# A change to a kernel

A Trainium2 kernel in raw Bass. Each change is traced through the code before it is run; then its result is given, and at the end why.

## The inputs

From the reference program:

~~~python
D_MODEL = 1024
BATCH = 1
SEQ = 256
DEPTH = 1
GRID_W = 64
CTX_LEN = 256
EPS = 1e-6
MLSTM_HEADS = 4
MLSTM_DH = 128
MLSTM_W = MLSTM_HEADS * MLSTM_DH
MLSTM_GATES = 2 * 2 * MLSTM_HEADS
MLSTM_CHUNK = 128
ATTN_Q_HEADS = 8
ATTN_KV_HEADS = 2
ATTN_GROUP = ATTN_Q_HEADS // ATTN_KV_HEADS
ATTN_DH = 64
ATTN_Q_W = ATTN_Q_HEADS * ATTN_DH
ATTN_KV_W = ATTN_KV_HEADS * ATTN_DH
WINDOW = 128
ATTN_BLOCK = 128
ROPE_BASE = 10000.0
ROPE_AXIS_FREQS = ATTN_DH // 4
N_BRANCH = 2
IN_SIZES = (MLSTM_W, MLSTM_W, MLSTM_W, MLSTM_W, MLSTM_GATES,
            ATTN_Q_W, ATTN_KV_W, ATTN_KV_W, N_BRANCH * D_MODEL)
D_IN = 4 * MLSTM_W + MLSTM_GATES + ATTN_Q_W + 2 * ATTN_KV_W + N_BRANCH * D_MODEL
PEER_HEADS = 8
PEER_N_KEYS = 128
PEER_N_EXPERTS = PEER_N_KEYS * PEER_N_KEYS
PEER_KEY_DIM = 256
PEER_HALF = PEER_KEY_DIM // 2
PEER_TOPK = 16
PEER_BLOCK = 128
D_MIX = D_MODEL
D_FOURIER = D_MIX // 4
FOURIER_GROUPS = 4
D_FG = D_FOURIER // FOURIER_GROUPS
HEAD_DIM = 64
CONV_WIDTH = 3
def setup_inputs(seed=0):
    out = dict(first_inputs(seed))
    for name, value in second_inputs(seed + 1).items():
        if name != "x":
            out[name + "_2"] = value
    return out
def setup_inputs(seed=0):
    import zlib
    import numpy as np
    out = dict(_drawn_inputs(seed))
    spreads = {}
    factors = {'mlstm_norm_g': 3.467,
     'attn_q_norm_g': 8.0,
     'attn_k_norm_g': 8.0,
     'attn_sink': 8.0,
     'norm1_2': 3.029,
     'norm2_2': 3.413,
     'rpb_2': 8.0,
     'b_rg_2': 64.0,
     'b_re_2': 8.0}
    for name, (base, spread) in spreads.items():
        noise = np.random.default_rng([zlib.crc32(name.encode()), seed]).standard_normal(out[name].shape)
        drawn = base * np.exp(spread * noise) if base else spread * noise
        out[name] = __import__('jax').numpy.asarray(drawn.astype(out[name].dtype))
    for name, factor in factors.items():
        out[name] = (out[name] * factor).astype(out[name].dtype)
    return out
~~~

## The kernel

This version passes the check below. Parts that the changes do not touch are left out, as marked.

~~~python
from contextlib import ExitStack
import numpy as np
import concourse.bass as bass
from concourse import mybir
F32 = mybir.dt.float32
F32R = mybir.dt.float32r
U32 = mybir.dt.uint32
ALU = mybir.AluOpType
ACT = mybir.ActivationFunctionType
X = mybir.AxisListType.X
P = 128
D = 1024
KD = D // P
T = 256
# ... lines 15 to 18 left out
SLAB = 4096
SLOTS = 4
# ... lines 21 to 30 left out
GROUP = 8
# ... lines 32 to 34 left out
QUAD = 4
ROOM = 32
QUADS = NE // QUAD
MAX_ROUNDS = T // ROOM
Q_SLABS = 12
ADA_SLABS = 6 * D // 512
ADA_FIRST = 4
# ... lines 42 to 54 stand in the diff
N_SLABS = S_MOE + QUADS * Q_SLABS
# ... lines 56 to 72 left out
for _name, _w in (("b_gates", 16), ("g_mlstm", 512), ("g_q", DH), ("g_k", DH), ("sink", AH),
                  ("b_router", NG + NE)):
    ROWS[_name] = (_n, _w)
# ... lines 76 to 82 stand in the diff
        def sb(name, n, dt=F32):
            return ctx.enter_context(nc.sbuf_tensor(name, [P, n], dt))
        def sem(name):
            return ctx.enter_context(nc.semaphore(name))
# ... lines 87 to 96 left out
        big, o_big = placed("big", 20080)
        scratch = sb("scratch", 4096)
        xT = sb("xT", KD * T)
        hT, o_hT = placed("hT", KD * T)
        hcT, o_hcT = placed("hcT", KD * T)
# ... lines 102 to 104 left out
        conds = sb("conds", KD * 2 * ROOM)
# ... lines 106 to 109 left out
        small = sb("small", 640)
        pick = sb("pick", 3 * T)
        ps = ctx.enter_context(nc.psum_tensor("ps", [P, 8 * 512], F32))
        def bank(b, n=512, at=0):
            return ps[:, b * 512 + at:b * 512 + at + n]
        def const(name):
            o, w = CONSTS[name]
            return cst[:, o:o + w]
        def colv(name):
            o, w = COLS[name]
            return col[:, o:o + w]
# ... lines 121 to 123 left out
        def at(t, o, n):
            return t[:, o:o + n]
# ... lines 126 to 136 left out
        sigO = at(big, 6160, 1024)
        gat = at(big, 7184, 64)
        aqN = at(big, 7248, 1024)
# ... lines 140 to 152 left out
        probsT = [at(big, 19052, 512), at(big, 19564, 512)]
# ... lines 154 to 161 left out
        sigG = scratch
# ... lines 163 to 165 left out
        R0 = HALF_E1 * T + 2048
        top1 = at(big, R0, 256)
        idx1 = at(big, R0 + 256, 256)
# ... lines 169 to 176 stand in the diff
        h_lo = over("h_lo", KD * T, o_hT)
        w_hi = [over(f"w_hi{i}", CHUNK, o_big + 4 * (16384 + i * CHUNK)) for i in range(2)]
# ... lines 179 to 239 left out
        mod_filled = sem("mod_filled")
        mod_stored = sem("mod_stored")
# ... lines 242 to 247 left out
        bank_filled = sem("bank_filled")
        bank_emptied = sem("bank_emptied")
# ... lines 250 to 262 left out
        kT_stored = sem("kT_stored")
# ... lines 264 to 270 left out
        num_used = sem("num_used")
# ... lines 272 to 304 left out
        h_hi_ready = sem("h_hi_ready")
# ... lines 306 to 311 stand in the diff
        gelu_ready = sem("gelu_ready")
# ... lines 313 to 321 left out
        adarow_stored = sem("adarow_stored")
# ... lines 323 to 342 left out
        dve_step = sem("dve_step")
# ... lines 344 to 352 stand in the diff
            def load(n, slot, value):
                if value is not None:
# ... lines 355 to 374 left out
# ... lines 375 to 391 stand in the diff
                with pool.Fori(0, groups // 2) as g:
                    for s in range(2):
                        pool.wait_ge(oh1_ready, g * 2 + (half * groups + s + 1))
                        o1 = oh1[s].rearrange("p (m e) -> p m e", m=GROUP)
                        nc.gpsimd.tensor_tensor(
                            o1, o1, pick[:, bass.ds(g * (2 * GROUP) + (s * GROUP + 2 * T), GROUP)].unsqueeze(2)
                            .broadcast_to([P, GROUP, HALF_E1]), ALU.mult).then_inc(ohw_ready, 1)
        @block.scalar
        def _(act):
# ... lines 401 to 405 left out
            act.dma_start(conds[:, :], cond).then_inc(cond_loaded, 16)
            for dst, src in ((cst, consts), (col, cols), (row, rows), (xT, x_t), (hcT, ctx_t)):
# ... lines 408 to 416 stand in the diff
                act.wait_ge(norm_inv, i + 1)
# ... lines 418 to 423 left out
            unit = [0]
            def empty(dst, func=ACT.Copy, scale=1.0, src=None):
# ... lines 426 to 432 stand in the diff
            for c in range(4):
                empty(kN[:, c * 512:(c + 1) * 512], scale=KEY_SCALE)
            for c in range(4):
                empty(vA[:, c, :, 0:P], src=lambda b: bank(b).rearrange("p (h v) -> p h v", h=HEADS))
            for c in range(4):
                u = unit[0]
                unit[0] += 1
                act.wait_ge(bank_filled, u + 1)
                nc.scalar.activation(gat[:, c * 16:(c + 1) * 16], bank(u % 8, 16), ACT.Copy)
                nc.scalar.activation(akN[:, c * P:(c + 1) * P], bank(u % 8, P, 16), ACT.Copy)
                nc.scalar.activation(avN[:, c * P:(c + 1) * P], bank(u % 8, P, 16 + P),
# ... lines 444 to 455 stand in the diff
            step(nc.scalar.activation(soft, soft, ACT.Exp, scale=-1.0))
            nc.scalar.activation(soft, soft, ACT.Ln, bias=1.0).then_inc(soft_ready, 1)
            for c in range(2):
                act.wait_ge(kT_filled, c + 1)
# ... lines 460 to 473 stand in the diff
# ... lines 474 to 476 left out
                nc.scalar.activation(pair[n % 2], bank(1 + n % 2), ACT.Copy).then_inc(smatT_stored, 1)
            act.wait_ge(hms_ready, 1)
# ... lines 479 to 484 stand in the diff
# ... lines 485 to 488 left out
            def attention(blk):
# ... lines 490 to 507 left out
                for u in range(first, first + UNITS):
# ... lines 509 to 516 stand in the diff
# ... lines 517 to 522 left out
            nc.scalar.activation(h_hi[:, :], hT[:, :], ACT.Copy).then_inc(h_hi_ready, 1)
            for c in range(8):
                empty(qTr[:, c * 512:(c + 1) * 512])
            for t in range(NT):
                for b in range(4):
                    act.wait_ge(rscores_filled, t * 4 + b + 1)
# ... lines 529 to 535 stand in the diff
                nc.scalar.activation(w_hi[q % 2][:, :], slab[n % SLOTS][:, (q % 4) * CHUNK:(q % 4 + 1) * CHUNK],
# ... lines 537 to 546 stand in the diff
                        nc.scalar.activation(gate[:, bass.ds(i * (16 * T) + p * 512, 512)] if not isinstance(i, int)
                                             else gate[:, i * 16 * T + p * 512:i * 16 * T + (p + 1) * 512],
                                             bank(p % 4), ACT.Gelu_apprx_tanh).then_inc(gelu_ready, 1)
# ... lines 550 to 557 stand in the diff
                def weight_high(q, i=0):
                    o = (q - q0) * T
                    src = gate[:, bass.ds(i * (16 * T) + o, T)] if not isinstance(i, int) else \
# ... lines 561 to 568 stand in the diff
                        high(q0 + j, i)
                        weight_high(q0 + j, i)
# ... lines 571 to 577 left out
            for t in range(NT):
                nc.scalar.activation(choice[t][:, 256:384], choice[t][:, 256:384], ACT.Exp).then_inc(texp_ready, 1)
            pview = pick.rearrange("p (i m) -> p i m", i=3)
            for t in range(NT):
# ... lines 582 to 587 stand in the diff
            weights_high(1)
            act.wait_ge(peer_half, 2)
            for dst, src in ((bias2, rpb), (wf, w_four), (wr, w_router)):
                act.dma_start(dst, src).then_inc(small2_loaded, 16)
# ... lines 592 to 636 left out
        def _(pe):
            def weights(n, i=None):
                v = 16 * (n // SLOTS + 1)
                pe.wait_ge(slab_loaded[n % SLOTS], v if i is None else i * 16 + v)
                return slab[n % SLOTS]
# ... lines 642 to 644 left out
            def mm(*a, signal=None, **kw):
                ins = nc.tensor.matmul(*a, **kw)
                if signal is not None:
                    ins.then_inc(signal, 1)
                elif spent[0]:
                    ins.then_inc(slab_used, 1)
                    spent[0] = False
            def slab_done():
                assert not spent[0]
                spent[0] = True
            def chain(dst, pairs, signal=None):
                for k, (a, b) in enumerate(pairs):
                    last = k == len(pairs) - 1
# ... lines 658 to 679 stand in the diff
                sq = scratch[:, (i % 2) * 2048:(i % 2) * 2048 + 2048]
# ... lines 681 to 684 left out
            unit = [0]
            def fill(parts, after=None):
                u = unit[0]
                unit[0] += 1
# ... lines 689 to 695 stand in the diff
                return [(w[:, k, j * P:(j + 1) * P], h[:, k * T:(k + 1) * T]) for k in range(KD)]
            def k_view(n, width=512):
                return weights(n)[:, 0:KD * width].rearrange("p (k n) -> p k n", k=KD)
            pe.wait_ge(norm_done, 2 * KD)
            tiles = ((hcT, 0), (hcT, 1), (hT, 0), (hT, 1))
            for s, width in ((S_K, 512), (S_V, 512), (S_GKV, 272)):
# ... lines 702 to 704 left out
                slab_done()
            w = k_view(S_Q)
# ... lines 707 to 723 stand in the diff
                nc.tensor.matmul(bank(0, 16, 16 * d), const(f"tri{d}"), lf[:, 16 * d:16 * d + 16],
# ... lines 725 to 731 left out
            for n in range(8):
                pe.wait_ge(diag_ready, n + 1)
# ... lines 734 to 743 stand in the diff
# ... lines 744 to 747 left out
            for n in range(6):
# ... lines 749 to 753 left out
                for h in range(HEADS):
# ... lines 755 to 763 stand in the diff
# ... lines 764 to 770 left out
                else:
                    pe.wait_ge(num_used, n)
# ... lines 773 to 777 left out
                for h in range(HEADS):
                    ins = nc.tensor.matmul(ps[:, 6 * 512 + h * 256:6 * 512 + h * 256 + 129],
# ... lines 780 to 790 stand in the diff
                         for pr in (2 * n, 2 * n + 1) for t in range(NT)])
            for n, k in enumerate((kR, kSw)):
                turn(2 + n, [k[:, c * P:(c + 1) * P] for c in (2, 3, 0, 1)])
            def attention(blk):
                first = blk * UNITS
                def keys(h):
                    if blk == 0:
                        kv, base = h // 4, h % 2
# ... lines 799 to 822 left out
                def apply(u):
# ... lines 824 to 827 left out
                    chain(bank(4 + u % 2, P), [(probsT[u % 2][:, c * P:(c + 1) * P], values(c, h))
                                               for c in range(4)], head_filled)
# ... lines 830 to 845 stand in the diff
# ... lines 846 to 874 left out
            pe.wait_ge(bank_emptied, unit[0])
# ... lines 876 to 886 left out
            def open_sums():
                for b in range(4):
                    mm(bank(4 + b), ones, zeros512, start=True, stop=True)
# ... lines 890 to 907 stand in the diff
                        for k in range(KD):
                            hk = slice(k * T, (k + 1) * T)
                            wl, hh = split_product(dst, q, k * P, h_hi[:, hk], h_lo[:, hk], k == 0)
                            mm(dst, wl, hh, start=False, stop=k == KD - 1, signal=chunk_used if k == KD - 1 else None)
# ... lines 912 to 920 stand in the diff
# ... lines 921 to 925 left out
                def gates(g, s, half=half):
                    n = g * 2 + (half * groups + s)
                    pe.wait_ge(ohw_ready, n + 1)
                    pe.wait_ge(oh2_ready, n + 1)
                    if not (isinstance(g, int) and half == 0):
                        pe.wait_ge(weight_ready, n - 1)
                    for m in range(GROUP):
                        n2 = min(2, GROUP - m) * HALF_E1
                        mm(bank(s, n2, m * HALF_E1), oh2[s][:, m * P:(m + 1) * P],
                           oh1[s][:, m * HALF_E1:m * HALF_E1 + n2], start=True, stop=True,
# ... lines 936 to 949 stand in the diff
                            wl, gh = split_product(dst, q, c * P, g_hi[q % 2][:, :], g_lo[q % 2][:, :], False,
                                                   skip_group_check=True)
                            mm(dst, wl, gh, start=False, stop=True, skip_group_check=True,
                               signal=chunk_used if c == KD - 1 else None)
# ... lines 954 to 1076 left out
        def _(dve):
# ... lines 1078 to 1084 left out
            def squares(i, src):
                sq = scratch[:, (i % 2) * 2048:(i % 2) * 2048 + 2048]
                V.tensor_tensor(sq, src[:, :], src[:, :], ALU.mult).then_inc(norm_sq, 1)
            def norm(i, src, dst, g, scale):
# ... lines 1089 to 1098 left out
                for k in range(KD):
                    V.scalar_tensor_tensor(out=dst[:, k * T:(k + 1) * T], in0=src[:, k * T:(k + 1) * T],
                                           scalar=gain[:, k:k + 1], in1=rstd[:, :], op0=ALU.mult,
                                           op1=ALU.mult).then_inc(norm_scaled if scale is not None else norm_done, 1)
# ... lines 1103 to 1112 stand in the diff
            dve.wait_ge(mod_stored, ADA_FIRST)
# ... lines 1114 to 1126 left out
            dve.wait_ge(bank_emptied, 12)
# ... lines 1128 to 1138 left out
            V.tensor_tensor(lf, lf, soft, ALU.subtract).then_inc(lf_ready, 1)
# ... lines 1140 to 1145 left out
            def place_diag(n):
                if n >= 2:
                    dve.wait_ge(rrow_filled, n - 1)
# ... lines 1149 to 1155 stand in the diff
                    place_diag(n + 1)
# ... lines 1157 to 1159 left out
                if p >= 2:
# ... lines 1161 to 1168 stand in the diff
            ex = lambda q: exin[:, 8 * q:8 * q + 8].rearrange("p (d h) -> p d h", d=2)
# ... lines 1170 to 1207 left out
            for n in range(6):
# ... lines 1209 to 1213 left out
                src, dst = (state[0][d], state[0][d]) if p < 2 else (state[0][d], state[1][d])
# ... lines 1215 to 1217 left out
                else:
                    V.tensor_tensor(t1, ps4(4), bc(new), ALU.mult).then_inc(cloc_used, 1)
# ... lines 1220 to 1227 stand in the diff
                p, d = n // 2, n % 2
# ... lines 1229 to 1231 left out
            for n in range(4):
# ... lines 1233 to 1236 left out
                V.tensor_tensor(t1, t1, ps4(6), ALU.add).then_inc(num_used, 1)
                dve.wait_ge(num_used, n + 1)
# ... lines 1239 to 1255 left out
            step(V.tensor_scalar(rs8, rs8, 1.0 / P, EPS, ALU.mult, ALU.add))
# ... lines 1257 to 1262 stand in the diff
            step(V.tensor_scalar(rq, rq, 1.0 / DH, EPS, ALU.mult, ALU.add))
# ... lines 1264 to 1268 left out
            dve.wait_ge(bank_emptied, 18)
            V.tensor_tensor(hN, hN, sigO, ALU.mult).then_inc(m_ready, 1)
# ... lines 1271 to 1291 left out
            def attention(blk, dst):
# ... lines 1293 to 1308 left out
                def store_turned(u):
# ... lines 1310 to 1312 left out
                    V.tensor_copy(probsT[u % 2], bank(2 + u % 2)).then_inc(probsT_stored, 1)
# ... lines 1314 to 1325 left out
                for u in range(first, first + UNITS):
                    if u + 1 < first + UNITS:
                        logits(u + 1)
# ... lines 1329 to 1337 stand in the diff
            for b in range(4):
# ... lines 1339 to 1343 left out
            def residual(block_, part, base, src=0):
                for j in range(KD):
                    if src == 0:
                        dve.wait_ge(y_filled, base + 1 + j // 4)
# ... lines 1348 to 1377 left out
            def look_up(t):
# ... lines 1379 to 1391 left out
                V.tensor_tensor(cv, tv, tv[:, :, 0:1].broadcast_to([P, RH, TOPK]), ALU.subtract).then_inc(top_ready, 1)
                dve.wait_ge(top_ready, t + 1)
            dve.wait_ge(h_hi_ready, 1)
            dve.wait_ge(bank_filled, UNITS_B1 + UNITS_Q)
            V.tensor_tensor(h_lo[:, :], hT[:, :], h_hi[:, :].bitcast(F32), ALU.subtract).then_inc(h_lo_ready, 1)
            for t in range(NT):
                dve.wait_ge(rscores_stored, 4 * (t + 1))
# ... lines 1399 to 1404 stand in the diff
                step(V.tensor_reduce(zsum[:, 0:RH], cv, X, ALU.add))
# ... lines 1406 to 1410 left out
            groups = T // GROUP
            gview = gate.rearrange("p (e m) -> p m e", m=T)
            for half in range(2):
# ... lines 1414 to 1420 stand in the diff
                        dve.wait_ge(gate_filled, n - 1)
                    o = g * (2 * GROUP) + s * GROUP
                    V.tensor_tensor(oh1[s].rearrange("p (m e) -> p m e", m=GROUP),
                                    iota[:, half * HALF_E1:(half + 1) * HALF_E1].unsqueeze(1)
                                    .broadcast_to([P, GROUP, HALF_E1]),
                                    pick[:, bass.ds(o, GROUP)].unsqueeze(2).broadcast_to([P, GROUP, HALF_E1]),
                                    ALU.is_equal).then_inc(oh1_ready, 1)
                    V.tensor_tensor(oh2[s].rearrange("p (m e) -> p m e", m=GROUP),
                                    iota.unsqueeze(1).broadcast_to([P, GROUP, P]),
                                    pick[:, bass.ds(o + T, GROUP)].unsqueeze(2).broadcast_to([P, GROUP, P]),
                                    ALU.is_equal).then_inc(oh2_ready, 1)
                def weigh(g, s, half=half):
                    n = g * 2 + (half * groups + s)
                    dve.wait_ge(gate_filled, n + 1)
                    w = gview[:, bass.ds(g * (2 * GROUP) + s * GROUP, GROUP), :]
                    V.tensor_tensor(w, bank(s).rearrange("p (m e) -> p m e", m=GROUP), w, ALU.mult).then_inc(weight_ready, 1)
# ... lines 1437 to 1452 stand in the diff
            dve.wait_ge(peer_half, 2)
# ... lines 1454 to 1464 left out
            dve.wait_ge(bank_emptied, UNITS_B1 + UNITS_Q + UNITS_B2)
# ... lines 1466 to 1590 left out
def kernel(**inputs):
# ... lines 1592 to 1596 left out
    slabs = np.zeros((N_SLABS, P, SLAB), np.float32)
# ... lines 1598 to 1618 left out
# ... lines 1619 to 1627 stand in the diff
# ... lines 1628 to 1630 left out
    for q in range(QUADS):
        es = slice(q * QUAD, (q + 1) * QUAD)
        s0 = S_MOE + q * Q_SLABS
# ... lines 1634 to 1666 left out
    args = [nc.dram_tensor(k, v.shape, mybir.dt.from_np(v.dtype), kind="ExternalInput").ap() for k, v in arrays.items()]
    args.append(nc.dram_tensor("out", (P, KD * T), F32, kind="ExternalOutput").ap())
# ... lines 1669 to 1672 left out
~~~

## The check

Each version is built for the chip and then run in the instruction-level simulator with its race detector on. The run must end, and the outputs must be finite and agree with the reference within bounds. A version can fail by a data race, a semaphore race, a deadlock, NaN or inf, wrong values, a read of memory that it has not written, or a refusal by the build. The simulator fills memory that was never written with NaN and refuses most reads of bytes that still belong to an earlier tile.

## Change 1, to the kernel above

~~~diff
--- before.py
+++ after.py
@@ -42,13 +42,14 @@
 S_ADA = 0
 S_K, S_V, S_GKV, S_Q, S_AQ, S_O, S_MG = (ADA_FIRST + i for i in range(7))
 S_ADA2 = S_MG + 4
-S_BM = S_ADA2 + 2 * ADA_SLABS - ADA_FIRST
+S_BM = S_ADA2 + ADA_SLABS - ADA_FIRST
 S_BA = S_BM + 1
 S_OUT = S_BA + 1
 S_QUERY = S_OUT + 2
 S_PEER = S_QUERY + 4
 HALF_SLABS = HALF_E1 // 4
-S_K2 = S_PEER + 4 * HALF_SLABS
+S_ADA3 = S_PEER + HALF_SLABS
+S_K2 = S_PEER + 4 * HALF_SLABS + ADA_SLABS
 S_V2, S_Q2, S_FH2, S_G2 = (S_K2 + i for i in range(1, 5))
 S_OUT2 = S_G2 + 1
 S_MOE = S_OUT2 + 2
@@ -76,7 +77,13 @@
     _n += _w
 N_ROW = _n
 def ada_slab(n):
-    return S_ADA + n if n < ADA_FIRST else S_ADA2 + n - ADA_FIRST
+    if n < ADA_FIRST:
+        return S_ADA + n
+    return S_ADA2 + n - ADA_FIRST if n < ADA_SLABS else S_ADA3 + n - ADA_SLABS
+CHUNKS = 4 * HALF_SLABS
+GP_CHUNKS = CHUNKS - 16
+def chunk_slab(q):
+    return S_PEER + q // 4 + (ADA_SLABS if q >= CHUNKS else 0)
 def two_block_kernel(nc, w_stream, cond, x_t, ctx_t, ctx2_t, consts, cols, rows, sub_keys, rpb,
                      w_four, w_router, out):
     with ExitStack() as ctx:
@@ -169,8 +176,9 @@
         top2 = at(big, R0 + 512, 128)
         pos = at(big, R0 + 640, 128)
         posa = at(big, R0 + 768, 128)
-        choice = [at(conds, 0, 384), at(small, 0, 384)]
-        zsum = at(conds, 384, 16)
+        choice = [at(big, R0 + 1024, 384), at(small, 0, 384)]
+        zsum = at(big, R0 + 1408, 16)
+        ada_rows2 = at(scratch, 3072, 512)
         gate = at(big, 0, HALF_E1 * T)
         CHUNK = 1024
         h_hi = over("h_hi", KD * T, o_hcT)
@@ -306,6 +314,7 @@
         h_lo_ready = sem("h_lo_ready")
         hi_ready = sem("hi_ready")
         lo_ready = sem("lo_ready")
+        lo_ready_gp = sem("lo_ready_gp")
         ghi_ready = sem("ghi_ready")
         glo_ready = sem("glo_ready")
         chunk_used = sem("chunk_used")
@@ -344,9 +353,11 @@
         act_step = sem("act_step")
         pool_step = sem("pool_step")
         block = ctx.enter_context(nc.Block())
-        CHUNKS = 4 * HALF_SLABS
         UNITS_B1 = 4 + 4 + 4 + 2 + 2 + 2 + 8
+        UNITS_RING = 4 + 4 + 4 + 2
         UNITS_Q = 8
+        def unit_bank(u):
+            return 6 + u % 2 if UNITS_RING <= u < UNITS_B1 else u % 8
         UNITS_B2 = 14
         @block.sync
         def _(sp):
@@ -375,17 +386,17 @@
             with sp.If(n_rounds > 1):
                 with sp.Fori(1, n_rounds) as r:
                     expert_round(r)
-        def low_part(engine, ops, q, i):
-            n = S_PEER + q // 4
+        def low_part(engine, ops, q, i, signal):
+            n = chunk_slab(q)
             o = (q % 4) * CHUNK
             engine.wait_ge(hi_ready, i * 16 + (q + 1))
             ops.tensor_tensor(slab_lo[n % SLOTS][:, o:o + CHUNK], slab[n % SLOTS][:, o:o + CHUNK],
-                              w_hi[q % 2][:, :].bitcast(F32), ALU.subtract).then_inc(lo_ready, 1)
+                              w_hi[q % 2][:, :].bitcast(F32), ALU.subtract).then_inc(signal, 1)
         @block.gpsimd
         def _(pool):
-            with pool.Fori(0, CHUNKS // 16) as i:
+            with pool.Fori(0, CHUNKS // 16 - 1) as i:
                 for j in range(16):
-                    low_part(pool, nc.gpsimd, j, i)
+                    low_part(pool, nc.gpsimd, j, i, lo_ready_gp)
             pool.wait_ge(pick_ready, NT)
             groups = T // GROUP
             for half in range(2):
@@ -408,9 +419,9 @@
                 act.dma_start(dst[:, :], src).then_inc(inputs_loaded, 16)
             act.wait_ge(cond_loaded, 16)
             nc.scalar.activation(conds[:, :], conds[:, :], ACT.Silu).then_inc(cond_ready, 1)
-            def ada_row(n, buf):
+            def ada_row(n, buf, b=6):
                 act.wait_ge(adarow_filled, n + 1)
-                nc.scalar.activation(buf, bank(6), ACT.Copy).then_inc(adarow_stored, 1)
+                nc.scalar.activation(buf, bank(b), ACT.Copy).then_inc(adarow_stored, 1)
             for n in range(ADA_FIRST):
                 ada_row(n, big[:, 0:512])
             def norm(i, dst, shift):
@@ -426,7 +437,8 @@
                 u = unit[0]
                 unit[0] += 1
                 act.wait_ge(bank_filled, u + 1)
-                nc.scalar.activation(dst, bank(u % 8) if src is None else src(u % 8), func,
+                b = unit_bank(u)
+                nc.scalar.activation(dst, bank(b) if src is None else src(b), func,
                                      scale=scale).then_inc(bank_emptied, 1)
             norm(0, hT, lambda k: modc(0, 0, k, 0))
             norm(1, hcT, lambda k: modc(0, 0, k, 1))
@@ -444,12 +456,6 @@
                                      ACT.Copy).then_inc(bank_emptied, 1)
             for c in range(2):
                 empty(qT[:, c * 512:(c + 1) * 512])
-            for c in range(2):
-                empty(aqN[:, c * 512:(c + 1) * 512])
-            for c in range(2):
-                empty(sigO[:, c * 512:(c + 1) * 512], ACT.Sigmoid)
-            for c in range(8):
-                empty(sigG[:, c * 512:(c + 1) * 512], ACT.Sigmoid)
             soft = small[:, 64:96]
             act.wait_ge(gates_biased, 1)
             step(nc.scalar.activation(soft, small[:, 32:64], ACT.Abs))
@@ -460,14 +466,19 @@
                 nc.scalar.activation(
                     kTl.rearrange("p (h t) -> p h t", h=HEADS)[:, :, c * P:(c + 1) * P],
                     bank(6 + c).rearrange("p (h t) -> p h t", h=HEADS), ACT.Copy).then_inc(kT_stored, 1)
-            for n in range(ADA_FIRST, ADA_FIRST + 4):
-                ada_row(n, probsT[0])
+            for c in range(2):
+                empty(aqN[:, c * 512:(c + 1) * 512])
+            for c in range(2):
+                empty(sigO[:, c * 512:(c + 1) * 512], ACT.Sigmoid)
+            def merge_gates(c):
+                empty(sigG[:, c * 512:(c + 1) * 512], ACT.Sigmoid)
+            merge_gates(0)
             act.wait_ge(exps_in, 1)
             nc.scalar.activation(small[:, 400:504], small[:, 296:400], ACT.Exp).then_inc(exps_out, 1)
             act.wait_ge(decay_in, 4)
             nc.scalar.activation(decay[:, :], decay[:, :], ACT.Exp).then_inc(decay_out, 1)
-            for n in range(ADA_FIRST + 4, ADA_SLABS):
-                ada_row(n, probsT[0])
+            for c in range(1, 4):
+                merge_gates(c)
             for n in range(4):
                 act.wait_ge(smatT_filled, n + 1)
                 if n >= 2:
@@ -479,6 +490,8 @@
             nc.scalar.activation(small[:, 512:520], small[:, 512:520], ACT.Sqrt).then_inc(hrstd_ready, 1)
             act.wait_ge(qkms_ready, 1)
             nc.scalar.activation(small[:, 520:544], small[:, 520:544], ACT.Sqrt).then_inc(qkrstd_ready, 1)
+            for c in range(4, 8):
+                merge_gates(c)
             def turned(n, dst):
                 act.wait_ge(turn_filled, n + 1)
                 nc.scalar.activation(dst, bank(n % 8), ACT.Copy).then_inc(turn_stored, 1)
@@ -509,8 +522,8 @@
                     softmax(u)
                     if u + 2 < first + UNITS:
                         scale(u + 2)
-                    if blk == 0 and u < ADA_SLABS:
-                        ada_row(ADA_SLABS + u, hcT[:, 0:512])
+                    if blk == 0 and u % 2 == 0:
+                        ada_row(ADA_FIRST + u // 2, hcT[:, 0:512])
             attention(0)
             for n in range(2):
                 turned(4 + n, mT[:, n * 512:(n + 1) * 512])
@@ -529,7 +542,7 @@
                     nc.scalar.activation(sc[t][:, b * 512:(b + 1) * 512], bank(4 * t + b),
                                          ACT.Copy).then_inc(rscores_stored, 1)
             def high(q, i=0):
-                n = S_PEER + q // 4
+                n = chunk_slab(q)
                 act.wait_ge(slab_loaded[n % SLOTS], i * 16 + 16 * (n // SLOTS + 1))
                 if not (isinstance(i, int) and q < 2):
                     act.wait_ge(chunk_used, i * 16 + (q - 1))
@@ -537,10 +550,11 @@
                                      ACT.Copy).then_inc(hi_ready, 1)
             def activations(half):
                 q0 = 2 * half * CHUNKS
-                def turn_(i):
+                def turn_(i, stop=18):
                     for p in range(8):
-                        high(q0 + 2 * p + 2, i)
-                        high(q0 + 2 * p + 3, i)
+                        if 2 * p + 2 < stop:
+                            high(q0 + 2 * p + 2, i)
+                            high(q0 + 2 * p + 3, i)
                         act.wait_ge(chunk_used, i * 16 + (q0 + 2 * p + 2))
                         if half:
                             act.wait_ge(peer_half, half)
@@ -550,8 +564,10 @@
                 if half == 0:
                     high(0)
                     high(1)
-                with act.Fori(0, CHUNKS // 16) as i:
+                with act.Fori(0, CHUNKS // 16 - (half == 0)) as i:
                     turn_(i)
+                if half == 0:
+                    turn_(CHUNKS // 16 - 1, 16)
             def weights_high(half):
                 q0 = (2 * half + 1) * CHUNKS
                 act.wait_ge(weight_ready, (half + 1) * (T // GROUP))
@@ -561,8 +577,10 @@
                         gate[:, i * 16 * T + o:i * 16 * T + o + T]
                     act.wait_ge(chunk_used, i * 16 + (q - 1))
                     nc.scalar.activation(g_hi[q % 2][:, :], src, ACT.Copy).then_inc(ghi_ready, 1)
-                weight_high(q0)
-                weight_high(q0 + 1)
+                for j in range(2):
+                    if half == 0:
+                        high(q0 + j)
+                    weight_high(q0 + j)
                 last = CHUNKS // 16 - 1
                 with act.Fori(0, last) as i:
                     for j in range(2, 18):
@@ -582,6 +600,9 @@
                 act.wait_ge(choiceT_filled, t + 1)
                 nc.scalar.activation(pview[:, :, t * P:(t + 1) * P], bank(t, 384).rearrange("p (i m) -> p i m", i=3),
                                      ACT.Copy).then_inc(pick_ready, 1)
+            with act.Fori(0, ADA_SLABS // SLOTS) as i:
+                for j in range(SLOTS):
+                    ada_row(i * SLOTS + (ADA_SLABS + j), ada_rows2, 2)
             weights_high(0)
             activations(1)
             act.dma_start(hcT[:, :], ctx2_t).then_inc(ctx2_loaded, 16)
@@ -658,22 +679,24 @@
                     mm(dst, a, b, start=k == 0, stop=last, signal=signal if last else None)
             pe.wait_ge(cond_ready, 1)
             cnd = conds.rearrange("p (k m c) -> p k m c", k=KD, m=2)
-            def ada(n, buf):
-                w = weights(ada_slab(n)).rearrange("p (k n) -> p k n", k=KD)
+            def ada_rows(w, m, b=6):
+                w = w.rearrange("p (k n) -> p k n", k=KD)
                 for k in range(KD):
                     j = k % 4
-                    mm(ps[32 * j:32 * j + 32, 6 * 512:7 * 512], cnd[:, k, n // ADA_SLABS, :], w[:, k, :],
+                    mm(ps[32 * j:32 * j + 32, b * 512:(b + 1) * 512], cnd[:, k, m, :], w[:, k, :],
                        start=k < 4, stop=k >= 4, signal=adarow_filled if k == KD - 1 else None)
                 slab_done()
+            def ada_turn(n, buf, b=7):
                 pe.wait_ge(adarow_stored, n + 1)
-                if n:
+                if not isinstance(n, int) or n:
                     pe.wait_ge(mod_stored, n)
                 for j in range(4):
-                    mm(bank(7, 2, 2 * j), buf[:, j * P:(j + 1) * P], const("pairs"), start=True, stop=True,
+                    mm(bank(b, 2, 2 * j), buf[:, j * P:(j + 1) * P], const("pairs"), start=True, stop=True,
                        signal=mod_filled if j == 3 else None)
             pe.wait_ge(inputs_loaded, 16 * 5)
             for n in range(ADA_FIRST):
-                ada(n, big[:, 0:512])
+                ada_rows(weights(ada_slab(n)), 0)
+                ada_turn(n, big[:, 0:512])
             pe.wait_ge(mod_stored, ADA_FIRST)
             def norm(i):
                 b = 6 + i % 2
@@ -689,7 +712,7 @@
                 if u >= 8:
                     pe.wait_ge(bank_emptied, u - 7)
                 for i, (o, n, pairs) in enumerate(parts):
-                    chain(bank(u % 8, n, o), pairs, bank_filled if i == len(parts) - 1 else None)
+                    chain(bank(unit_bank(u), n, o), pairs, bank_filled if i == len(parts) - 1 else None)
             def by_token(h, t, w, n):
                 return [(0, n, [(h[:, k * T + t * P:k * T + (t + 1) * P], w[:, k, 0:n]) for k in range(KD)])]
             def by_feature(h, w, j):
@@ -707,17 +730,33 @@
             for j in range(0, 4, 2):
                 fill([(0, T, by_feature(hT, w, j)), (T, T, by_feature(hT, w, j + 1))])
             slab_done()
+            pe.wait_ge(bank_emptied, unit[0])
+            spare = []
             for s in (S_AQ, S_O):
-                w = k_view(s)
                 for t in range(NT):
-                    fill(by_token(hT, t, w, 512))
-                slab_done()
+                    for o in range(0, 512, T):
+                        spare.append((s, o, lambda w, t=t, o=o: [(hT[:, k * T + t * P:k * T + (t + 1) * P],
+                                                                  w[:, k, o:o + T]) for k in range(KD)]))
             for s in range(S_MG, S_MG + 4):
-                w = k_view(s)
-                for j in range(0, 4, 2):
-                    fill([(0, T, by_feature(hT, w, j)), (T, T, by_feature(hT, w, j + 1))])
-                slab_done()
-            pe.wait_ge(bank_emptied, unit[0])
+                for j in range(4):
+                    spare.append((s, (j % 2) * T, lambda w, j=j: by_feature(hT, w, j)))
+            spare_at = [0]
+            def fill_spare(count):
+                for _ in range(count):
+                    s, o, pairs = spare[spare_at[0]]
+                    last_of_slab = spare_at[0] % 4 == 3
+                    spare_at[0] += 1
+                    u = unit[0]
+                    if o == 0:
+                        if u < UNITS_RING + 2:
+                            pe.wait_ge(kT_stored, u - UNITS_RING + 1)
+                        else:
+                            pe.wait_ge(bank_emptied, u - 1)
+                    else:
+                        unit[0] += 1
+                    chain(bank(unit_bank(u), T, o), pairs(k_view(s)), bank_filled if o else None)
+                    if last_of_slab:
+                        slab_done()
             pe.wait_ge(lf_ready, 1)
             lf = small[:, 96:128]
             for d in range(2):
@@ -734,10 +773,8 @@
                 if n >= 2:
                     pe.wait_ge(rrow_used, n - 1)
                 nc.tensor.matmul(bank(1 + n % 2), ones, pair[n % 2], start=True, stop=True).then_inc(rrow_filled, 1)
-                if n == 0:
-                    pe.wait_ge(kT_stored, 2)
-                if n % 2:
-                    ada(ADA_FIRST + n // 2, probsT[0])
+                fill_spare(1)
+            fill_spare(2)
             for c in range(2):
                 pe.wait_ge(kT_stored, c + 1)
                 for h in range(HEADS):
@@ -755,9 +792,8 @@
                     ins = nc.tensor.matmul(ps[:, 4 * 512 + h * 256:4 * 512 + h * 256 + 129],
                                            pair[n % 2][:, h * P:(h + 1) * P], vA[:, c, h, :], start=True, stop=True)
                 ins.then_inc(cloc_filled, 1)
-                if 1 <= n <= 4:
-                    ada(ADA_FIRST + 3 + n, probsT[0])
-            pe.wait_ge(mod_stored, ADA_SLABS)
+                fill_spare(1)
+            pe.wait_ge(bank_emptied, unit[0])
             for n in range(4):
                 p, d = n // 2, n % 2
                 lc = (p, p ^ 1)[d]
@@ -780,11 +816,12 @@
                                            pair[n % 2][:, h * P:(h + 1) * P], vA[:, 2 + lc, h, :],
                                            start=True, stop=True)
                 ins.then_inc(num_filled, 1)
+            pe.wait_ge(num_used, 4)
+            fill_spare(8)
             def turn(n, srcs):
                 for j, s in enumerate(srcs):
                     ins = nc.tensor.transpose(bank(n % 8, P, j * P), s, ident)
                 ins.then_inc(turn_filled, 1)
-            pe.wait_ge(num_used, 4)
             pe.wait_ge(roped, 1)
             for n in range(2):
                 turn(n, [qR[:, t * 512 + pr * P:t * 512 + (pr + 1) * P]
@@ -830,16 +867,19 @@
                 scores(first)
                 scores(first + 1)
                 for u in range(first, first + UNITS):
+                    if blk == 0 and u % 2 == 0:
+                        ada_rows(weights(ada_slab(ADA_FIRST + u // 2)), 0)
                     turn_probs(u)
                     if u > first:
                         apply(u - 1)
                     if u + 2 < first + UNITS:
                         scores(u + 2)
-                    if blk == 0 and u < ADA_SLABS:
-                        ada(ADA_SLABS + u, hcT[:, 0:512])
+                    if blk == 0 and u % 2:
+                        ada_turn(ADA_FIRST + u // 2, hcT[:, 0:512])
                 apply(first + UNITS - 1)
             pe.wait_ge(turn_stored, 4)
             attention(0)
+            pe.wait_ge(mod_stored, ADA_SLABS)
             pe.wait_ge(m_ready, 1)
             pe.wait_ge(head_stored, UNITS)
             for i, src in enumerate((hN, aN)):
@@ -890,18 +930,20 @@
             open_sums()
             groups = T // GROUP
             for half in range(2):
-                base = S_PEER + half * 2 * HALF_SLABS
                 def split_product(dst, q, o, high, low, start, i=None, **kw):
-                    n = S_PEER + q // 4
+                    n = chunk_slab(q)
                     wl = slab_lo[n % SLOTS][:, (q % 4) * CHUNK + o:(q % 4) * CHUNK + o + P]
                     wh = w_hi[q % 2][:, o:o + P]
                     mm(dst, wh, high, start=start, stop=False, **kw)
                     mm(dst, wh, low, start=False, stop=False, **kw)
                     return wl, high
-                def activations(i, q0=4 * (base - S_PEER), half=half):
+                def activations(i, by_gpsimd=False, q0=2 * half * CHUNKS, half=half):
                     for j in range(16):
                         q = q0 + j
-                        pe.wait_ge(lo_ready, i * 16 + (q + 1))
+                        if by_gpsimd:
+                            pe.wait_ge(lo_ready_gp, i * 16 + (q + 1))
+                        else:
+                            pe.wait_ge(lo_ready, i * 16 + (q + 1 - GP_CHUNKS))
                         if j % 2 == 0 and not (isinstance(i, int) and half == 0 and j < 8):
                             pe.wait_ge(gelu_ready, i * 8 + (half * CHUNKS // 2 + j // 2 - 3))
                         dst = bank((j // 2) % 4, T, (j % 2) * T)
@@ -912,9 +954,11 @@
                         if j % 4 == 3:
                             slab_done()
                 pe.wait_ge(h_lo_ready, 1)
-                activations(0)
-                with pe.Fori(1, HALF_SLABS // 4) as i:
-                    activations(i)
+                activations(0, half == 0)
+                with pe.Fori(1, HALF_SLABS // 4 - (half == 0)) as i:
+                    activations(i, half == 0)
+                if half == 0:
+                    activations(HALF_SLABS // 4 - 1)
                 pe.wait_ge(gelu_ready, (half + 1) * 2 * HALF_SLABS)
                 if half == 0:
                     for t in range(NT):
@@ -936,14 +980,25 @@
                            signal=gate_filled if m == GROUP - 1 else None)
                 for s in range(2):
                     gates(0, s)
-                with pe.Fori(1, groups // 2) as g:
-                    for s in range(2):
-                        gates(g, s)
+                if half:
+                    with pe.Fori(1, groups // 2) as g:
+                        for s in range(2):
+                            gates(g, s)
+                else:
+                    with pe.Fori(0, ADA_SLABS // SLOTS) as i:
+                        for j in range(SLOTS + 1):
+                            for s in range(2):
+                                gates(i * (SLOTS + 1) + (j + 1), s)
+                            if j:
+                                ada_turn(i * SLOTS + (ADA_SLABS + j - 1), ada_rows2, 3)
+                            if j < SLOTS:
+                                ada_rows(weights(S_ADA3 + j, i), 1, 2)
+                    pe.wait_ge(mod_stored, 2 * ADA_SLABS)
                 pe.wait_ge(weight_ready, (half + 1) * groups)
                 def combine(i, q0=(2 * half + 1) * CHUNKS):
                     for j in range(16):
                         q = q0 + j
-                        pe.wait_ge(lo_ready, i * 16 + (q + 1))
+                        pe.wait_ge(lo_ready, i * 16 + (q + 1 - GP_CHUNKS))
                         pe.wait_ge(glo_ready, i * 16 + (half * CHUNKS + j + 1))
                         for c in range(KD):
                             dst = bank(4 + c // 2, T, (c % 2) * T)
@@ -1103,10 +1158,11 @@
             squares(0, xT)
             squares(1, hcT)
             md = mod.rearrange("p (n c) -> p n c", c=2)
-            def ada(n):
+            def ada(n, b=7):
                 dve.wait_ge(mod_filled, n + 1)
-                V.tensor_tensor(md[:, 4 * n:4 * n + 4, :], bank(7, 8).rearrange("p (j c) -> p j c", c=2),
-                                colv("b_ada")[:, 4 * n:4 * n + 4].unsqueeze(2).broadcast_to([P, 4, 2]),
+                at4 = bass.ds(n * 4, 4)
+                V.tensor_tensor(md[:, at4, :], bank(b, 8).rearrange("p (j c) -> p j c", c=2),
+                                colv("b_ada")[:, at4].unsqueeze(2).broadcast_to([P, 4, 2]),
                                 ALU.add).then_inc(mod_stored, 1)
             for n in range(ADA_FIRST):
                 ada(n)
@@ -1149,7 +1205,7 @@
                 V.tensor_tensor(h3(pair[n % 2]), idb, rr[:, 4 * n:4 * n + 4].unsqueeze(2).broadcast_to([P, HEADS, P]),
                                 ALU.mult).then_inc(diag_ready, 1)
             place_diag(0)
-            dve.wait_ge(bank_filled, UNITS_B1)
+            dve.wait_ge(bank_filled, 12)
             for n in range(8):
                 d, p = n // 4, n % 4
                 if n + 1 < 8:
@@ -1161,8 +1217,6 @@
                     dst = h3(decay[:, (2 * d + p - 2) * 512:(2 * d + p - 1) * 512])
                     ins = V.tensor_tensor(dst, rowb, const(f"seen{d}").unsqueeze(1).broadcast_to([P, HEADS, P]), ALU.add)
                 ins.then_inc(rrow_used, 1)
-                if n % 2:
-                    ada(ADA_FIRST + n // 2)
             dve.wait_ge(rrow_used, 8)
             for n in range(4):
                 ins = V.tensor_reduce(lmax[:, 4 * n:4 * n + 4], h3(decay[:, n * 512:(n + 1) * 512]), X, ALU.max)
@@ -1220,8 +1274,6 @@
                     step(V.tensor_tensor(dst, src, bc(old), ALU.mult))
                     dve.wait_ge(cloc_used, n + 1)
                     step(V.tensor_tensor(dst, dst, t1, ALU.add))
-                if 1 <= n <= 4:
-                    ada(ADA_FIRST + 3 + n)
             dve.wait_ge(decay_out, 1)
             dve.wait_ge(qk_filled, 2)
             for n in range(4):
@@ -1257,6 +1309,7 @@
             V.reciprocal(rs8, rs8).then_inc(hms_ready, 1)
             sqk = at(big, 16464, 1536)
             rq = small[:, 520:544]
+            dve.wait_ge(bank_emptied, 16)
             step(V.tensor_tensor(sqk[:, 0:1024], aqN, aqN, ALU.mult))
             step(V.tensor_tensor(sqk[:, 1024:1536], akN, akN, ALU.mult))
             step(V.tensor_reduce(rq, sqk.rearrange("p (h s) -> p h s", s=DH), X, ALU.add))
@@ -1329,9 +1382,11 @@
                     store_turned(u)
                     if u > first:
                         finish(u - 1)
-                    if blk == 0 and 1 <= u <= ADA_SLABS:
-                        ada(ADA_SLABS + u - 1)
+                    if blk == 0 and u >= 2 and u % 2 == 0:
+                        ada(ADA_FIRST + u // 2 - 1)
                 finish(first + UNITS - 1)
+                if blk == 0:
+                    ada(ADA_SLABS - 1)
             attention(0, aN)
             dve.wait_ge(branch_filled, 2)
             dve.wait_ge(bank_emptied, UNITS_B1)
@@ -1399,6 +1454,8 @@
                 for h in range(RH):
                     choose(t, h)
                 look_up(t)
+            for j in range(CHUNKS - 16, CHUNKS):
+                low_part(dve, V, j, 0, lo_ready)
             for t in range(NT):
                 cv = choice[t][:, 256:384].rearrange("p (h k) -> p h k", h=RH)
                 dve.wait_ge(texp_ready, t + 1)
@@ -1414,7 +1471,7 @@
                 if half:
                     with dve.Fori(0, CHUNKS // 16) as i:
                         for j in range(16):
-                            low_part(dve, V, 2 * CHUNKS + j, i)
+                            low_part(dve, V, 2 * CHUNKS + j, i, lo_ready)
                 def one_hots(g, s, half=half):
                     n = g * 2 + (half * groups + s)
                     if not (isinstance(g, int) and half == 0):
@@ -1437,16 +1494,26 @@
                 for s in range(2):
                     one_hots(0, s)
                 dve.wait_ge(gelu_ready, (half + 1) * 2 * HALF_SLABS)
-                with dve.Fori(1, groups // 2) as g:
-                    for s in range(2):
-                        weigh(g - 1, s)
-                        one_hots(g, s)
+                if half:
+                    with dve.Fori(1, groups // 2) as g:
+                        for s in range(2):
+                            weigh(g - 1, s)
+                            one_hots(g, s)
+                else:
+                    with dve.Fori(0, ADA_SLABS // SLOTS) as i:
+                        for j in range(SLOTS + 1):
+                            for s in range(2):
+                                weigh(i * (SLOTS + 1) + j, s)
+                                one_hots(i * (SLOTS + 1) + (j + 1), s)
+                            if j >= 2:
+                                ada(i * SLOTS + (ADA_SLABS + j - 2), 3)
+                        ada(i * SLOTS + (ADA_SLABS + SLOTS - 1), 3)
                 for s in range(2):
                     weigh(groups // 2 - 1, s)
                 with dve.Fori(0, CHUNKS // 16) as i:
                     for j in range(16):
                         q = (2 * half + 1) * CHUNKS + j
-                        low_part(dve, V, q, i)
+                        low_part(dve, V, q, i, lo_ready)
                         dve.wait_ge(ghi_ready, i * 16 + (half * CHUNKS + j + 1))
                         V.tensor_tensor(g_lo[q % 2][:, :], gate[:, bass.ds(i * (16 * T) + j * T, T)],
                                         g_hi[q % 2][:, :].bitcast(F32), ALU.subtract).then_inc(glo_ready, 1)
@@ -1619,9 +1686,9 @@
     u = a["peer_u"][0].reshape(2 * HALF_SLABS, 512, KD, P).reshape(2 * HALF_SLABS, 4, P, KD, P).transpose(0, 4, 1, 3, 2).reshape(2 * HALF_SLABS, P, SLAB)
     v = a["peer_v"][0].reshape(2 * HALF_SLABS, 4, P, D).transpose(0, 2, 1, 3).reshape(2 * HALF_SLABS, P, SLAB)
     for half in range(2):
-        s0 = S_PEER + 2 * half * HALF_SLABS
-        slabs[s0:s0 + HALF_SLABS] = u[half * HALF_SLABS:(half + 1) * HALF_SLABS]
-        slabs[s0 + HALF_SLABS:s0 + 2 * HALF_SLABS] = v[half * HALF_SLABS:(half + 1) * HALF_SLABS]
+        for phase, w in enumerate((u, v)):
+            s0 = chunk_slab((2 * half + phase) * CHUNKS)
+            slabs[s0:s0 + HALF_SLABS] = w[half * HALF_SLABS:(half + 1) * HALF_SLABS]
     w = a["w_in_2"][0]
     put(S_Q2, w[:, 256:768])
     put(S_K2, w[:, 768:1280])
~~~

### Trace

1. Hunks in order.
- Slab constants: ADA2 becomes 8 slabs, ADA3 is 12 slabs after the first peer half-phase, `chunk_slab` skips them.
- `choice[0]` and `zsum` leave `conds` for `big` R0+1024 and R0+1408. `ada_rows2` is scratch 3072..3584.
- `lo_ready_gp` is added, `unit_bank` gives banks 6/7 to units 14..25, `low_part` takes a signal, and Pool does 48 chunks.
- ACT: the empties are re-ordered and `merge_gates` is split. Attention's `ada_row` runs on even units. `turn_` gets a stop, `weights_high` calls `high`, and a Fori stores 12 ada rows from bank 2.
- PE: `ada` splits into `ada_rows`/`ada_turn`. `fill_spare` spreads AQ, O and MG. The peer activations split 48/16, and the gates loop carries the ADA3 work in banks 2/3.
- DVE: `ada` takes bank and dynamic n; `bank_filled` wait 26 becomes 12; a `bank_emptied` 16 wait is added; 16 low parts are added; the half-0 loop is 3 x 5 groups.
- Host: slabs are placed through `chunk_slab`.

2. Slab numbering. HALF_E1 is 64 (one-hots of 128 keys in two halves), so HALF_SLABS is 16 and CHUNKS 64. `S_PEER` falls by 12, and `S_K2` gains 12 back, so the total holds. Twelve is a multiple of SLOTS, so chunk 64 stays in chunk 48's slot. The host uses the same `chunk_slab` for 0, 64, 128 and 192. Consumption order is AQ, O, four MG, eight ADA2, then the rest, as numbered.

3. Does `fill_spare` cover its work? AQ and O give 4 halves each, MG 16: 24 entries, 12 units. The calls are 8 + 2 + 6 + 8 = 24. `spare_at % 4 == 3` falls on each slab's fourth entry. The pending `spent` is consumed by the next chain's first unsignalled mm, so the assertion in `slab_done` holds. The second half's `start=True` clears bits over the whole bank, but the first half has finished accumulating, and its data stay.

4. Banks 6/7. Unit 14 waits `kT_stored` 1 and unit 15 waits 2, which frees the transposes in `bank(6 + c)`. Unit 16 waits `bank_emptied` 15, so unit 14 is read. Before num uses ps from 6*512, PE waits `bank_emptied, unit[0]` = 22. ACT has by then issued aqN 2, sigO 2 and gates 0..3: 14 + 8 = 22. Afterwards `num_used` 4 precedes `fill_spare(8)`.

5. Can those waits lock? Ten halves fill units 14..18, and ACT drains exactly those before `exps_in`. In the six-trip loop unit 21 at n=4 waits `bank_emptied` 20, which needs `merge_gates(1)`, after `decay_in` 4. The old code already made PE at n=1 wait for an ACT row placed after `decay_in`, so the new demand is later and weaker. In the last eight, unit 24 needs unit 22 emptied, after ACT's `hms_ready` and `qkms_ready`. DVE reaches those after `num_used` 4 and `bank_emptied` 16, neither of which needs the last spares.

6. Readers of moved outputs. aqN is units 14, 15 and DVE adds `bank_emptied, 16` before squaring it. sigO is units 16, 17, covered by the existing wait 18. sigG is guarded by `bank_emptied, UNITS_B1` = 26.

7. Does DVE overwrite hT while spares still read it? The old wait 26 made hT and hcT idle before the diag loop. The new wait 12 covers the twelve K, V and GKV units, the only ones reading hcT; spares read hT until unit 25. The placements of decay, state, qR and similar buffers are left out. No printed write lands on hT in that span, so nothing printed breaks, but this is the least visible place.

8. Attention, with 16 units. Rows n=4 go out at u=0, ACT stores after softmax(0), PE turns at u=1 once `adarow_stored` is 5, DVE adds at u=2 after finish(1). PE at u=3 waits `mod_stored` 5; DVE's finish(1) needs apply(1), issued at PE u=2. At the end, u=15 turns n=11 and waits 11, supplied by DVE at u=14; DVE adds n=11 after the loop. PE then waits `mod_stored` 12 before the branches, so DVE's later wait on `branch_filled` also covers its own final write. Bank 6 is rewritten only after PE's `adarow_stored` wait.

9. Low parts. Pool increments only `lo_ready_gp` to 48 and DVE only `lo_ready`, so neither wait can be met by the other's increments. Final activations(3) wait 48 + (q + 1 - 48), that is 1..16. Combine at q=64 waits 17, and half 1 at q=128 waits 81 = 16 + 64 + 1. Correct. DVE places these before `texp_ready`; ACT runs its half-0 activations before that Exp, so no cycle follows. Reuse of `slab_lo` by a different engine is ordered through PE `chunk_used`, ACT `high` and `hi_ready`.

10. `high` at the boundary. Fori trips 0..2 reach chunks 48 and 49 at p=7; `turn_(3, 16)` stops at 63. `weights_high(0)` then does 64 and 65, waiting `chunk_used` 63 and 64. Half 1 still gets its first two from its preceding `turn_`. No chunk is done twice.

11. Gates with ADA3. Indices i*5+j+1 run 1..15, matching 16 pairs. PE turn 12+4i+j-1 is issued at j=1..4. DVE adds at j=2,3,4 and once after. At PE j=2 the turn needs the previous add, at DVE j=2 after weigh(2) and one_hots(3); gates(2) is already filled and gates(3) comes just before that turn. At j=4 the turn needs DVE's add at j=4, which needs weigh(4) only. The next trip repeats this, so it advances.

12. Memory there. Bank 2 is rewritten after the preceding turn waited `adarow_stored`; bank 3 after `mod_stored`. Both are free of gelu reads by the earlier `gelu_ready` wait. `ada_rows2` is overwritten after `adarow_filled` n+1, whose matmul follows the earlier turn; the Trainium skill's TensorE page says matmuls complete in program order. The four row matmuls sit in different 32-partition quadrants, and per the PSUM page a `first_mm` clears only the quadrants written, so k=4..7 accumulate properly. `slab_done` is followed by gates' unsignalled first mm in every j, so `slab_used` advances.

13. `conds` must survive to ADA3; `choice[0]` has left it. The new place is 19456..19840 plus 16, above gate (16384), w_hi (18432) and posa (19328), inside 20080. The other tenants of scratch 3072 and of this `big` tail stand in omitted lines.

14. Weighing: counts, banks and cycles close. The riskiest new access is the late reading of hT by the spares beside DVE's buffers, where wait 12 closes hcT only, and hidden placements decide the rest. Next are `ada_rows2` and bank 2, closed by `adarow_stored` and `adarow_filled`. With no printed fault, the forecast is a pass; a data race through an overlay is the main alternative.

Verdict before the run: it passes the check (chance of passing: 75 in 100).

### Result

The version passed the check.

## Why change 1 passed

A near version failed with a data race:

~~~text
PsumBankConflict: PSUM bank conflict (core 0): PE WRITE(ps) and the earlier DVE READ(ps) both use PSUM bank 7, partitions 0-31, and nothing orders them: the earlier instruction is DVE instruction #312 and engine PE is only synchronized with DVE instructions through #311.
Prior Instruction I-8587 : DVE TensorTensor wait:S[mod_filled]>=12 out=[dt.float32@mod_set+88:[[192, 128], [1, 8]]] in=[dt.float32@ps_set+3584:[[4096, 128], [1, 8]], dt.float32@col_set+44:[[142, 128], [1, 4], [0, 2]]] op=AluOpType.add  update:S[mod_stored]++1
[cut]
~~~

From that version to this one (the hunks that bear on the fault; 11 others are left out):

~~~diff
--- before.py
+++ after.py
@@ -878,4 +880,5 @@
             pe.wait_ge(turn_stored, 4)
             attention(0)
+            pe.wait_ge(mod_stored, ADA_SLABS)
             pe.wait_ge(m_ready, 1)
             pe.wait_ge(head_stored, UNITS)
~~~

The weakest place is the end of `attention(0)`. DVE's last addition there, `ada(ADA_SLABS - 1)`, stands after `finish(first + UNITS - 1)`. PE's `pe.wait_ge(head_stored, UNITS)` therefore does not cover it.

The near version's message names that instruction: `wait:S[mod_filled]>=12`, output `mod_set+88` (row 11: 4 x 11 x 2 = 88), input `ps_set+3584` (7 x 512, bank 7). PE was synchronized only through DVE #311, and the read is #312. #311 is likely the end of the last `finish`. Which PE instruction wrote bank 7 is not printed.

The passing version adds `pe.wait_ge(mod_stored, ADA_SLABS)` straight after `attention(0)`. The twelfth `mod_stored` increment belongs to that addition, so every later PE write to bank 7 follows the read.

Before change 1 the additions in attention ended at u = 12, ahead of DVE's later `finish` calls, so the `head_stored` wait likely covered them.

The rule comes from the message (two engines on one bank and partitions need an order), and the Trainium skill's PSUM page says the same: guard by bank x quadrant.

On a chip. No chip run of this version is shown, and a pass in the simulator leaves that open.

The trace in hindsight. The forecast was right. Step 8 decided it, quoting "PE then waits `mod_stored` 12 before the branches", but it never named bank 7, the read that this wait protects.

Step 11 is false in "which needs `weigh(4)` only": `one_hots(5)` also precedes that addition on DVE, and the addition waits for `mod_filled`. `one_hots(5)` needs `gate_filled` 9 and 10, which `gates(4)` supplies, so there is still no cycle.

Step 13 is false in "The other tenants of scratch 3072 and of this `big` tail stand in omitted lines": `probsT` (19052 to 20076) and `sigG = scratch` are printed.

Step 14 ranked hT reads and `ada_rows2` above bank 7. The pass settles the hT doubt of step 7 and the overlays of step 13 for the simulator. The first rested on left-out placements, the second only in part.

To carry over. When an engine's PSUM read is moved behind the last increment that the next writer of that bank waits for, check that something else orders the writer behind that read, as here its own wait on that read's semaphore at its final count.
